# A change to a kernel

A Trainium2 kernel in Tile. Each change is traced through the code before it is run; then its result is given, and at the end why.

## The inputs

From the reference program:

~~~python
D_MODEL = 1024
BATCH = 1
SEQ = 1024
DEPTH = 2
CTX_LEN = 256
GRID_W = 64
HEAD_DIM = 64
D_MIX = D_MODEL
D_LRU = D_MIX // 2
LRU_BLOCKS = D_LRU // HEAD_DIM
LRU_BLOCK = D_LRU // LRU_BLOCKS
LRU_CONV_W = 4
LRU_PAD = (2, 1)
LRU_C = 8.0
GA_HEADS = D_MIX // 4 // HEAD_DIM
GA_KV = GA_HEADS // 2
WA_HEADS = D_MIX // 4 // HEAD_DIM
WA_KV = WA_HEADS // 2
WINDOW = 128
Q_BLOCK = 128
D_FF = 2816
FFN_CONV_W = 3
FFN_PAD = (1, 1)
ROPE_BASE = 10000.0
EPS = 1e-6
NEG_INF = -1e30
ATTN_SCALE = HEAD_DIM ** -0.5
IN_SPLITS = (D_LRU, D_LRU, GA_HEADS * HEAD_DIM, GA_KV * HEAD_DIM, GA_KV * HEAD_DIM,
             WA_HEADS * HEAD_DIM, WA_KV * HEAD_DIM, WA_KV * HEAD_DIM)
D_IN = sum(IN_SPLITS)
kernel_name = "hymba_style_rglru_gqa_swa_convffn_dit"
_drawn_inputs = setup_inputs
def setup_inputs(seed: int = 0) -> dict:
    key = jax.random.key(seed)
    ks = jax.random.split(key, 26)
    f32 = jnp.float32
    def nrm(k, shape, s):
        return jax.random.normal(k, shape, f32) * s
    u = jax.random.uniform(ks[12], (DEPTH, 2, D_LRU), f32, 0.9, 0.999)
    a0 = u ** (1.0 / LRU_C)
    lam = jnp.log(a0) - jnp.log1p(-a0)
    return {
        "x": nrm(ks[0], (BATCH, SEQ, D_MODEL), 1.0),
        "c": nrm(ks[1], (BATCH, D_MODEL), 1.0),
        "ctx": nrm(ks[2], (BATCH, CTX_LEN, D_MODEL), 1.0),
        "c_ctx": nrm(ks[3], (D_MODEL,), 1.0),
        "w_mod": nrm(ks[4], (DEPTH, D_MODEL, 6 * D_MODEL), 0.5 * D_MODEL ** -0.5),
        "b_mod": nrm(ks[5], (DEPTH, 6 * D_MODEL), 0.02),
        "norm1_g": 1.0 + nrm(ks[6], (DEPTH, D_MODEL), 0.05),
        "w_in": nrm(ks[7], (DEPTH, D_MODEL, D_IN), D_MODEL ** -0.5),
        "lru_conv_w": nrm(ks[8], (DEPTH, LRU_CONV_W, D_LRU), LRU_CONV_W ** -0.5),
        "lru_conv_b": nrm(ks[9], (DEPTH, D_LRU), 0.01),
        "lru_w_a": nrm(ks[10], (DEPTH, 2, LRU_BLOCKS, LRU_BLOCK, LRU_BLOCK), LRU_BLOCK ** -0.5),
        "lru_b_a": nrm(ks[11], (DEPTH, 2, D_LRU), 0.01),
        "lru_w_x": nrm(ks[13], (DEPTH, 2, LRU_BLOCKS, LRU_BLOCK, LRU_BLOCK), LRU_BLOCK ** -0.5),
        "lru_b_x": nrm(ks[14], (DEPTH, 2, D_LRU), 0.01),
        "lru_lam": lam,
        "ga_q_norm_g": 1.0 + nrm(ks[15], (DEPTH, HEAD_DIM), 0.05),
        "ga_k_norm_g": 1.0 + nrm(ks[16], (DEPTH, HEAD_DIM), 0.05),
        "wa_sink": nrm(ks[17], (DEPTH, WA_HEADS), 0.5),
        "w_out": nrm(ks[18], (DEPTH, D_MIX, D_MODEL), D_MIX ** -0.5),
        "norm2_g": 1.0 + nrm(ks[19], (DEPTH, D_MODEL), 0.05),
        "w_up": nrm(ks[20], (DEPTH, D_MODEL, 2 * D_FF), D_MODEL ** -0.5),
        "ffn_conv_w": nrm(ks[21], (DEPTH, FFN_CONV_W, 2 * D_FF), FFN_CONV_W ** -0.5),
        "ffn_conv_b": nrm(ks[22], (DEPTH, 2 * D_FF), 0.01),
        "w_down": nrm(ks[23], (DEPTH, D_FF, D_MODEL), D_FF ** -0.5),
        "final_norm_g": 1.0 + nrm(ks[24], (D_MODEL,), 0.05),
    }
def setup_inputs(seed=0):
    import zlib
    import numpy as np
    out = dict(_drawn_inputs(seed))
    spreads = {}
    factors = {'lru_b_a': 45.345,
     'lru_b_x': 24.375,
     'ga_q_norm_g': 8.0,
     'ga_k_norm_g': 8.0,
     'wa_sink': 64.0,
     'norm2_g': 3.007,
     'ffn_conv_b': 8.0}
    for name, (base, spread) in spreads.items():
        noise = np.random.default_rng([zlib.crc32(name.encode()), seed]).standard_normal(out[name].shape)
        drawn = base * np.exp(spread * noise) if base else spread * noise
        out[name] = jnp.asarray(drawn.astype(out[name].dtype))
    for name, factor in factors.items():
        out[name] = (out[name] * factor).astype(out[name].dtype)
    return out
~~~

## The kernel

This version passes the check below. Parts that the changes do not touch are left out, as marked.

~~~python
# ... lines 1 to 5 stand in the diff
from concourse import mybir
F32 = mybir.dt.float32
F32R = mybir.dt.float32r
BF16 = mybir.dt.bfloat16
AF = mybir.ActivationFunctionType
OP = mybir.AluOpType
AX = mybir.AxisListType
P = 128
D = 1024
KT = D // P
SEQ = 1024
CTX = 256
TOK = SEQ + CTX
DEPTH = 2
HD = 64
# ... lines 21 to 34 stand in the diff
    def take(self, name, shape, dtype=F32):
        t = self.b.sb(name, shape, dtype, self.base + self.at)
        n = int(np.prod(shape[1:])) * (2 if dtype == BF16 else 4)
        self.at += (n + 31) // 32 * 32
        assert self.at <= self.size, (name, self.at, self.size)
        return t
class Builder:
    def __init__(self, tc, io):
        self.tc, self.nc, self.io = tc, tc.nc, io
        self.n = 0
        self.ps_i = {}
    def sb(self, name, shape, dtype, off):
        self.n += 1
        return self.nc.alloc_sbuf_tensor_at(f"{name}_{self.n}", list(shape), dtype, offset=off).ap()
    def bank(self, ring):
        i = self.ps_i.get(ring, 0)
        self.ps_i[ring] = i + 1
        return self.banks[ring[i % len(ring)]]
    def act(self, out, in_, func=AF.Copy, **kw):
        return self.nc.scalar.activation(out, in_, func, **kw)
    def mm(self, out, lhsT, rhs, start, stop):
        return self.nc.tensor.matmul(out, lhsT, rhs, start=start, stop=stop)
    def tr(self, out, in_, n=P):
        return self.nc.tensor.transpose(out, in_, self.ident[:n, :n])
    def stt(self, out, in0, scalar, in1, op0, op1, eng=None):
        return (eng or self.nc.vector).scalar_tensor_tensor(out, in0, scalar, in1, op0=op0, op1=op1)
    def split(self, hi, lo, src, pool_lo=False):
        self.act(hi, src)
        if pool_lo:
            self.nc.gpsimd.tensor_tensor(lo, src, hi.bitcast(F32), op=OP.subtract)
        else:
            self.nc.vector.tensor_sub(lo, src, hi.bitcast(F32))
    def gemm(self, out, terms):
        n = len(terms) * 3
        i = 0
        for (wh, wl), (xh, xl) in terms:
            for a, b in ((wh, xh), (wh, xl), (wl, xh)):
                self.mm(out, a, b, i == 0, i == n - 1)
                i += 1
# ... lines 74 to 81 left out
        self.A0 = at; at += 40 * 2048
# ... lines 83 to 85 left out
        self.X0 = at
# ... lines 87 to 90 left out
    def wslot(self, off=None):
        if off is None:
            off = self.W0 + (self.w_i % 6) * 4096
            self.w_i += 1
        return self.sb("w", [P, 1024], F32R, off)
    def rawslot(self):
        t = self.sb("raw", [P, 1024], F32, self.R0 + (self.r_i % 2) * 4096)
        self.r_i += 1
        return t
    def weight(self, src, kk, n, offs=(None, None), pool_lo=True):
        raw = self.rawslot()
        self.nc.sync.dma_start(raw.rearrange("p (k n) -> p k n", k=kk), src)
        hi, lo = self.wslot(offs[0]), self.wslot(offs[1])
        self.split(hi, lo, raw, pool_lo=pool_lo)
        return hi.rearrange("p (k n) -> p k n", k=kk), lo.rearrange("p (k n) -> p k n", k=kk)
    def xtile(self, k, ch):
        if ch == "c":
            t = self.sb("ac", [P, 2, CTX], F32R, self.A0 + (32 + k) * 2048)
# ... lines 109 to 114 stand in the diff
        nc, io, rc = self.nc, self.io, self.rc
        cst = self.sb("cst", [P, 516 + 128], F32, self.X0)
        nc.sync.dma_start(cst, io["cst"])
        self.ident = rc.take("ident", [P, P])
# ... lines 119 to 125 left out
        self.ones = rc.take("ones", [P, 1])
# ... lines 127 to 130 left out
        self.pcol = [rc.take("pcol", [P, NROW]) for _ in range(DEPTH)]
        self.fcol = [rc.take("fcol", [P, 4, 44]) for _ in range(DEPTH)]
        self.mod = [rc.take("mod", [P, 6, 2, KT]) for _ in range(DEPTH)]
        self.gs = [rc.take("gs", [P, 2, 2, KT]) for _ in range(DEPTH)]
        self.cond = rc.take("cond", [P, KT, 32])
        self.lcol = rc.take("lcol", [P, DEPTH, 4, 8])
        self.qkg = [rc.take("qkg", [P, 2, HD]) for _ in range(DEPTH)]
# ... lines 138 to 166 stand in the diff
        nc, io = self.nc, self.io
        craw = self.sb("craw", [16, P], F32, self.X0 + 4096)
        nc.sync.dma_start(craw[0:8], io["c"][0].rearrange("(k p) -> k p", p=P))
        nc.sync.dma_start(craw[8:16], io["c_ctx"].rearrange("(k p) -> k p", p=P))
        ps = self.bank((6,))
# ... lines 172 to 178 stand in the diff
        rows = [(io["norm1_g"][l], O_N1, 8), (io["norm2_g"][l], O_N2, 8),
                (io["lru_conv_w"][l].rearrange("a b -> (a b)"), O_CW, 16),
                (io["lru_conv_b"][l], O_CB, 4),
                (io["lru_b_a"][l].rearrange("a b -> (a b)"), O_BA, 8),
                (io["lru_b_x"][l].rearrange("a b -> (a b)"), O_BX, 8),
                (io["lru_lam"][l].rearrange("a b -> (a b)"), O_LAM, 8),
# ... lines 185 to 195 stand in the diff
        ps = self.bank((6,))
# ... lines 197 to 205 stand in the diff
        nc.vector.tensor_scalar(lc[:, 0:2].rearrange("p a b -> p (a b)"), pc[:, O_BA:O_BA + 16], 0.5, None,
                                op0=OP.mult)
        lam = pc[:, O_LAM:O_LAM + 8]
        s = self.small[l]
        e, z, z2, t, r = (s[:, 8 * i:8 * i + 8] for i in range(5))
        nc.vector.tensor_scalar(t, lam, -1.0, None, op0=OP.mult)
        nc.vector.tensor_tensor(e, lam, t, op=OP.min)
        nc.vector.tensor_scalar(r, t, 0.0, None, op0=OP.max)
        self.act(e, e, AF.Exp)
        nc.vector.tensor_scalar(z, e, 2.0, None, op0=OP.add)
        nc.vector.reciprocal(z, z)
        nc.vector.tensor_tensor(z, z, e, op=OP.mult)
        nc.vector.tensor_tensor(z2, z, z, op=OP.mult)
        nc.vector.memset(t, 1.0 / 19.0)
        for n in range(17, 0, -2):
            nc.vector.tensor_tensor(t, t, z2, op=OP.mult)
            nc.vector.tensor_scalar(t, t, 1.0 / n, None, op0=OP.add)
        nc.vector.tensor_tensor(t, t, z, op=OP.mult)
        self.stt(t, t, 2.0, r, OP.mult, OP.add)
        nc.vector.tensor_scalar(lc[:, 2], t, 2.0, None, op0=OP.mult)
        nc.vector.tensor_scalar(lc[:, 3], t, -4.0, None, op0=OP.mult)
    def mod_step(self, l, step, raw=None):
        nc = self.nc
        j, k = divmod(step, KT)
        if raw is None:
            raw = self.rawslot()
        nc.sync.dma_start(raw, self.io["w_mod"][l][k * P:(k + 1) * P, j * D:(j + 1) * D])
        if k == 0:
            self.mod_ps = self.bank((7,))
        for g in range(4):
            self.nc.tensor.matmul(self.mod_ps[32 * g:32 * g + 32, :256], self.cond[:, k],
                                  raw[:, g * 256:(g + 1) * 256], start=(k == 0), stop=(k == KT - 1),
                                  tile_position=(0, 32 * g))
        if k < KT - 1:
            return
        s = self.sb("ms", [P, 256], F32, self.MS0)
        nc.vector.tensor_copy(s, self.mod_ps[:, :256])
        ps = self.bank((6,))
        for f in range(2):
            self.tr(ps[:, f * P:(f + 1) * P], s[:, f * P:(f + 1) * P])
        v = ps[:, :256].rearrange("p (f g c) -> p c g f", f=2, g=4)
        bm = self.pcol[l][:, O_BM + 8 * j:O_BM + 8 * j + 8].rearrange("p (g f) -> p g f", f=2)
        for c in range(2):
            nc.vector.tensor_tensor(self.mod[l][:, j, c].rearrange("p (g f) -> p g f", f=2), v[:, c], bm,
                                    op=OP.add)
        if j in (1, 4):
            w = 0 if j == 1 else 1
            g = self.pcol[l][:, (O_N1, O_N2)[w]:(O_N1, O_N2)[w] + 8]
            for c in range(2):
                self.stt(self.gs[l][:, w, c], self.mod[l][:, j, c], 1.0, g, OP.add, OP.mult)
    def rstd_from(self, out, v, t):
        nc = self.nc
        self.act(out, v, AF.Sqrt)
        nc.vector.reciprocal(out, out)
        nc.vector.tensor_tensor(t, out, out, op=OP.mult)
        nc.vector.tensor_tensor(t, t, v, op=OP.mult)
        nc.vector.tensor_scalar(t, t, -0.5, 1.5, op0=OP.mult, op1=OP.add)
        nc.vector.tensor_tensor(out, out, t, op=OP.mult)
# ... lines 264 to 285 stand in the diff
        self.rstd_from(y, v, t)
        return y
    def norm_apply(self, l, w, ch, x, y):
        nc = self.nc
        c0, n = CHUNKS[ch]
        c = 1 if ch == "c" else 0
        bc = self.bank((4, 5))
# ... lines 293 to 308 stand in the diff
        nc.gpsimd.memset(bd, 0.0)
        for a, name in ((0, "lru_w_a"), (1, "lru_w_x")):
            for o in range(2):
                for d in range(2):
# ... lines 313 to 326 stand in the diff
        if not gate:
            r = self.lru_raw(ct)
            p0 = PC if ch == "c" else PL + c0 - CTX
            self.act(r[:, p0:p0 + n], ps)
        else:
            self.act(self.lru_gate(ct)[:, c0:c0 + n], ps, AF.Gelu_apprx_tanh)
    def lslot(self, i, w=TOK):
        return self.sb("lru", [P, w], F32, self.X0 + i * 5120 + (32 if i else 0))
    def lru_raw(self, ct):
        if ct not in self.raws:
            r = self.raws[ct] = self.lslot(0, PAD)
            for a, b in ((0, 2), (258, 260), (1284, 1286)):
                self.nc.gpsimd.memset(r[:, a:b], 0.0)
        return self.raws[ct]
    def lru_gate(self, ct):
        if ct not in self.gates:
            self.gates[ct] = self.lslot(2)
        return self.gates[ct]
    def lru(self, l, ct):
        nc = self.nc
        need = l < DEPTH - 1
        pc, lc = self.pcol[l], self.lcol[:, l]
        r = self.raws[ct]
        u = self.lslot(1)
        cw = lambda i: pc[:, O_CW + 4 * i + ct:O_CW + 4 * i + ct + 1]
        for p0, c0, n in ((PC, 0, CTX), (PL, CTX, SEQ)):
            self.act(u[:, c0:c0 + n], r[:, p0:p0 + n], AF.Identity, bias=pc[:, O_CB + ct:O_CB + ct + 1],
                     scale=cw(2))
            for i, s in ((0, -2), (1, -1), (3, 1)):
                self.stt(u[:, c0:c0 + n], r[:, p0 + s:p0 + s + n], cw(i), u[:, c0:c0 + n], OP.mult, OP.add)
        hs = []
        for d in range(2):
            j = 4 * d + ct
            A, B, C = (self.lslot(3 + (self.lru_i + q) % 4) for q in range(3))
            self.lru_i += 3
            for dst, a in ((A, 0), (B, 1)):
                for ch in ("c", "A", "B"):
                    c0, n = CHUNKS[ch]
                    ps = self.bank((4, 5))
                    self.mm(ps[:, :n], self.bd[:, a, d, ct], u[:, c0:c0 + n], True, True)
                    self.act(dst[:, c0:c0 + n], ps[:, :n], AF.Tanh, scale=0.5, bias=lc[:, a, j:j + 1])
            self.act(C, A, AF.Tanh, scale=lc[:, 2, j:j + 1], bias=lc[:, 2, j:j + 1])
            self.act(A, A, AF.Exp, scale=lc[:, 3, j:j + 1], bias=lc[:, 3, j:j + 1])
            self.stt(C, A, 1.0, C, OP.add, OP.mult)
            nc.vector.tensor_scalar(A, C, -1.0, 1.0, op0=OP.mult, op1=OP.add)
            self.stt(C, A, 1.0, C, OP.add, OP.mult)
            self.act(C, C, AF.Sqrt, scale=0.25)
            self.stt(B, B, 1.0, u, OP.add, OP.mult)
            nc.vector.tensor_tensor(B, B, C, op=OP.mult)
            scan = nc.vector.tensor_tensor_scan
            if d == 0:
                scan(C, A, B, 0.0, OP.mult, OP.add)
            else:
                scan(C[:, :CTX][:, ::-1], A[:, :CTX][:, ::-1], B[:, :CTX][:, ::-1], 0.0, OP.mult, OP.add)
                scan(C[:, CTX:][:, ::-1], A[:, CTX:][:, ::-1], B[:, CTX:][:, ::-1], C[:, 0:1], OP.mult, OP.add)
            hs.append(C)
        c0 = 0 if need else CTX
        y = self.sb("ya", [P, TOK], F32, self.H0 + ct * 5120)
# ... lines 385 to 408 stand in the diff
        for grp in range(4):
            wp = [self.weight(win[:, 4 * q:4 * q + 4, 1024 + 256 * grp:1280 + 256 * grp], 4, 256,
                              pool_lo=False)
                  for q in range(2)]
            if grp == 3:
                self.attention_begin(l)
            for tt in range(10):
                if tt < 2 and not need and grp in (0, 2):
                    continue
                ch = "c" if tt < 2 else "A" if tt < 6 else "B"
                o = (tt if tt < 2 else (tt - 2) % 4) * P
                ps = self.bank((0, 1, 2, 3))[:, :256]
                i = 0
                for k in range(KT):
                    ah, al = (z[:, o:o + P] for z in x[ch][k])
                    wh, wl = (z[:, k % 4] for z in wp[k // 4])
                    for a, b in ((ah, wh), (ah, wl), (al, wh)):
                        self.mm(ps, a, b, i == 0, i == 23)
                        i += 1
                if grp == 0:
                    self.act(self.gq[tt // 5][:, tt % 5], ps)
                    if tt % 2:
                        next(fillers, None)
                elif grp == 1:
                    self.act(self.gk[:, tt], ps[:, :P])
                    self.act(self.gv[:, tt], ps[:, P:])
                else:
                    st = self.sb("st", [P, 256], F32, self.MS0 + 1024 * (tt % 2))
# ... lines 437 to 442 left out
        for _ in fillers:
            pass
    def rms_heads(self, l):
        nc = self.nc
        need = l < DEPTH - 1
# ... lines 448 to 452 left out
        for i, (x, nh, o, n) in enumerate(sets):
            m = n * nh
            sq = self.sb("sq", [P, 512], F32, self.RT + 2048 * (i % self.RN))
# ... lines 456 to 488 left out
    def kv_prep(self, g, K, V, idx):
# ... lines 490 to 495 left out
        for t, n in ((0, 4), (4, 4), (8, 2)):
            hl = self.tt2()[:, :n * P].rearrange("p (a b d) -> p a b d", a=n, b=2)
            src = K[:, t:t + n, g * HD:(g + 1) * HD]
# ... lines 499 to 515 left out
    def prologue(self, l, kind, g, q, ctxq, unit):
        nc = self.nc
        KA = unit["kv"][0]
        win = kind == "w"
# ... lines 520 to 523 left out
        Q = self.gq if kind == "g" else self.wq
        hl = self.tt2().rearrange("p (h b c d) -> p h b c d", h=2, b=2, c=2)
        for b in range(2):
            tt = b if ctxq else 2 + 2 * q + b
            src = Q[tt // 5][:, tt % 5, g * P:(g + 1) * P].rearrange("p (h d) -> p h d", h=2)
# ... lines 529 to 531 left out
        ps = self.bank((6,))
# ... lines 533 to 543 left out
        for h in range(2):
            for b in range(2):
# ... lines 546 to 550 left out
                else:
                    j = 2 * q + b
                    lo, hi = max(j - 1, 0), min(j + 1, 7)
# ... lines 554 to 580 left out
        ps = self.bank((6,))
# ... lines 582 to 586 left out
    def main(self, l, kind, g, q, ctxq, unit, mix, tick):
# ... lines 588 to 590 left out
        win = kind == "w"
# ... lines 592 to 602 left out
        O = self.bank((5,))
        nk = len(kts)
        for i, (kt, mk) in enumerate(kts):
            st = self.bank((0, 1, 2, 3))
            cols = slice(kt * P, (kt + 1) * P)
# ... lines 608 to 613 left out
            elif mk is not None:
                b, w = (1, 0) if mk == 1 else (0, 3)
                self.mm(sv[:, :, b], self.identb, self.masks[:, w].unsqueeze(1).to_broadcast([P, 2, P]), False, True)
            p = self.p_i % 4
            self.p_i += 1
            pf = self.sb("pf", [P, 512], F32, self.PP + 2048 * (3 * p))
            ph, pl = (self.sb("ph", [P, 512], F32R, self.PP + 2048 * (3 * p + 1 + z)) for z in range(2))
            self.act(pf, st, AF.Exp)
            if i % HI_M in HI_V:
# ... lines 623 to 629 stand in the diff
            one = Vt[:, kt * P:(kt + 1) * P]
            vl = Vt[:, 1280 + kt * HD:1280 + (kt + 1) * HD]
            self.mm(O, one, ph, i == 0, False)
            if i == 0 and win:
                for u in range(4):
                    self.mm(O[64:128, u * P:(u + 1) * P], unit["e"][:, u:u + 1].to_broadcast([P, HD]), self.ident,
                            False, False)
            self.mm(O[0:64], vl, ph, False, False)
            self.mm(O, one, pl, False, i == nk - 1)
            tick(nk - 1 - i)
        R = self.sb("R", [P, 256], F32, self.RY)
        y = self.sb("y", [P, 256], F32, self.RY + 1024)
# ... lines 642 to 650 stand in the diff
        self.split(hi[:, o:o + 256], lo[:, o:o + 256], y)
    def attention_begin(self, l):
        need = l < DEPTH - 1
        a = self.X0
# ... lines 655 to 671 left out
        self.preps = self.prep_all(l)
# ... lines 673 to 675 left out
    def prep_all(self, l):
        for un in self.units:
            kind, g, q, c = un
            idx = 2 * (kind == "w") + g
            if len(self.kvs) <= idx:
                K, V = (self.gk, self.gv) if kind == "g" else (self.wk, self.wv)
# ... lines 682 to 687 left out
    def attention(self, l, mix):
        units = self.units
        self.RT, self.RN = self.A0 + 30 * 2048, 2
        side = iter(())
        steps = 9
        def tick(left):
            i = self.cur
            next(side, None)
            if self.ready >= min(i + 3, len(units)):
                return
# ... lines 698 to 708 stand in the diff
            self.cur = i
            while self.ready <= i:
                next(self.preps)
                self.done = 0
# ... lines 713 to 720 left out
    def mix_lru(self, l, ct, mix):
        for ch in mix:
            c0, n = CHUNKS[ch]
            hi, lo = mix[ch][ct]
            self.split(hi, lo, self.ya[ct][:, c0:c0 + n])
    def load_window(self, l):
        nc = self.nc
        need = l < DEPTH - 1
        hs = lambda i, shape: self.sb("wq", shape, F32, self.H0 + i * 5120)
# ... lines 730 to 743 left out
    def out_proj(self, l, mix, chunks):
        nc, io = self.nc, self.io
        wout = io["w_out"][l].rearrange("(k p) n -> p k n", p=P)
        c0 = 0 if "c" in chunks else CTX
# ... lines 748 to 750 left out
        def one(n, ch, w):
            c0, m = CHUNKS[ch]
            ps = self.bank((0, 1, 2, 3))[:, :m]
            self.gemm(ps, [((w[0][:, k], w[1][:, k]), mix[ch][k]) for k in range(KT)])
            hv = self.h[n][:, c0:c0 + m]
            self.stt(hv, ps, self.mod[l][:, 2, 1 if ch == "c" else 0, n:n + 1], hv, OP.mult, OP.add)
# ... lines 757 to 763 left out
        for ch in chunks:
# ... lines 765 to 768 left out
    def ffn(self, l, x, chunks, fillers):
        nc, io = self.nc, self.io
        cs = "c" in chunks
        wup = io["w_up"][l].rearrange("(k p) n -> p k n", p=P)
        wdn = io["w_down"][l]
        fc = self.fcol[l]
        X = self.X0
        raws = [self.sb("fr", [P, PAD], F32, X + (4 + j) * 5152) for j in range(2)]
        for r in raws:
            for a, b in ((0, 2), (258, 260), (1284, 1286)):
                nc.gpsimd.memset(r[:, a:b], 0.0)
        a0 = PC if cs else PL
# ... lines 781 to 796 stand in the diff
            r = raws[z]
            self.act(c[:, a0:a1], r[:, a0:a1], AF.Identity, scale=fc[:, 1, t:t + 1], bias=fc[:, 3, t:t + 1])
            self.stt(c[:, a0:a1], r[:, a0 - 1:a1 - 1], fc[:, 0, t:t + 1], c[:, a0:a1], OP.mult, OP.add)
            self.stt(c[:, a0:a1], r[:, a0 + 1:a1 + 1], fc[:, 2, t:t + 1], c[:, a0:a1], OP.mult, OP.add)
            cv[j, z] = c[:, a0:a1]
            if z == 0:
                self.act(cv[j, 0], cv[j, 0], AF.Silu)
# ... lines 804 to 869 stand in the diff
        tc, nc, io = self.tc, self.nc, self.io
        pp = ctx.enter_context(tc.tile_pool(name="ps", bufs=1, space=bass.MemoryType.PSUM))
        self.banks = [pp.tile([P, 512], F32, name=f"bank{i}", tag=f"bank{i}") for i in range(8)]
        self.hsp = nc.dram_tensor("h_spill", [KT, P, TOK], F32).ap()
# ... lines 874 to 876 left out
        self.mr = [self.rc.take("mr", [P, 4, 2], F32R) for _ in range(3)]
        self.MS0 = self.rc.base + self.rc.at
        self.rc.at += 2048
# ... lines 880 to 903 stand in the diff
            fill = (self.mod_step(l + 1, s) for s in range(48)) if need else iter(())
            last = self.ffn(l, x, chunks, fill)
            if need:
                x = self.new_x(("A", "B", "c"))
                last(lambda ch: self.norm(l + 1, 0, ch, x[ch]))
            else:
                last(lambda ch: self.final(ch))
def host_constants():
# ... lines 912 to 922 left out
    row, col = (t // 64).astype(np.float32), (t % 64).astype(np.float32)
# ... lines 924 to 930 left out
def kernel(**inputs):
# ... lines 932 to 934 left out
    arrays, io = {}, {}
    for name, a in [(n, inputs[n]) for n in _INS] + list(host_constants().items()):
        a = np.ascontiguousarray(a)
        arrays[f"in_{name}"] = a
        io[name] = nc.dram_tensor(f"in_{name}", a.shape, mybir.dt.from_np(a.dtype), kind="ExternalInput").ap()
    io["out"] = nc.dram_tensor("out_0", (1, SEQ, D), F32, kind="ExternalOutput").ap()
# ... lines 941 to 944 left out
~~~

## The check

Each version is built for the chip and then run in the instruction-level simulator with its race detector on. The run must end, and the outputs must be finite and agree with the reference within bounds. A version can fail by a data race, a semaphore race, a deadlock, NaN or inf, wrong values, a read of memory that it has not written, or a refusal by the build. The simulator fills memory that was never written with NaN and refuses most reads of bytes that still belong to an earlier tile. Tile gives a tile its slot at its first write; tiles of one tag take their slots in the order in which the code first writes them, while other ready work may be reordered; a deadlock over slots is found when the kernel is built. The race detector takes semaphore waits and drains, with what follows from them, as order. Queue order serves between TensorE's matmuls and transposes, except in the row-tile case below; on another engine it does not order a compute instruction's write after an earlier compute instruction's read, whatever the distance. It also counts as data races, when nothing orders them, two engines on one PSUM bank and 32-partition quadrant, reads included; two matmuls from different row tiles of one tiling mode into one bank and quadrant; and two Pool instructions in which different Q7 cores both read or both write the same 16 partitions, the cores being counted from each operand's start partition. A wait on an engine's compute instruction covers its earlier compute instructions. Most reads of SBUF or PSUM bytes last written under another tensor's name are refused, padding included.

## Change 1, to the kernel above

~~~diff
--- before.py
+++ after.py
@@ -1,5 +1,6 @@
 import math
 from contextlib import ExitStack
+from itertools import chain
 import numpy as np
 import concourse.bass as bass
 import concourse.tile as tile
@@ -21,14 +22,15 @@
 DFF = 2816
 NH = DFF // P
 EPS = 1e-6
-CHUNKS = {"c": (0, CTX), "A": (CTX, 512), "B": (CTX + 512, 512)}
+CHUNKS = {"c": (0, CTX), "A": (CTX, 512), "B": (CTX + 512, 512), "B0": (CTX + 512, 256), "B1": (CTX + 768, 256)}
 PAD = 1288
 PC, PL = 2, 260
 NROW = 116
 O_N1, O_N2, O_CW, O_CB, O_BA, O_BX, O_LAM, O_BM, O_FG = 0, 8, 16, 32, 36, 44, 52, 60, 108
 SB0 = 16640
 SB_END = 229368
-HI_M, HI_V, LO_M, LO_V = 1,(),3,(0,)
+HI_M, HI_V, LO_M, LO_V = 1, (), 4, (0,)
+POOL_STAT = (3,)
 class Region:
     def __init__(self, b, base, size):
         self.b, self.base, self.size, self.at = b, base, size, 0
@@ -109,6 +111,10 @@
             return t[:, 0], t[:, 1]
         i = (0 if ch == "A" else 16) + 2 * k
         return tuple(self.sb("a", [P, 512], F32R, self.A0 + (i + j) * 2048) for j in range(2))
+    def xlo(self, k, ch):
+        if ch == "c":
+            return self.A0 + (32 + k) * 2048 + 1024
+        return self.A0 + ((0 if ch == "A" else 16) + 2 * k + 1) * 2048
     def new_x(self, chunks):
         return {ch: [self.xtile(k, ch) for k in range(KT)] for ch in chunks}
     def constants(self):
@@ -138,29 +144,25 @@
         self.sink = [rc.take("sink", [P, 4]) for _ in range(DEPTH)]
         self.small = [rc.take("small", [P, 60]) for _ in range(4)]
         self.mt = [rc.take("mt", [P, 32]) for _ in range(3)]
-    def load_x(self):
+    def load_x(self, ch):
         nc, io = self.nc, self.io
-        self.h = self.htiles()
-        src = [(io["ctx"][0], 0, 2), (io["x"][0], CTX, 4), (io["x"][0], CTX + 512, 4)]
-        ring = (0, 1, 2, 3)
-        i = 0
-        for ap, c0, nb in src:
-            r0 = c0 if c0 == 0 else c0 - CTX
-            toks = []
-            for b in range(nb):
-                t = self.sb("xt", [P, D], F32, self.A0 + ((c0 // P + b) % 10) * 4096)
-                nc.sync.dma_start(t, ap[r0 + b * P:r0 + (b + 1) * P, :])
-                toks.append(t)
-            for k in range(KT):
-                ps = self.bank(ring)
-                for b in range(nb):
-                    self.tr(ps[:, b * P:(b + 1) * P], toks[b][:, k * P:(k + 1) * P])
-                dst = self.h[k][:, c0:c0 + nb * P]
-                if i % 2:
-                    nc.vector.tensor_copy(dst, ps[:, :nb * P])
-                else:
-                    self.act(dst, ps[:, :nb * P])
-                i += 1
+        c0, n = CHUNKS[ch]
+        src = io["ctx"][0] if ch == "c" else io["x"][0, c0 - CTX:c0 - CTX + n]
+        o = self.A0 + {"A": 24, "B": 16, "c": 32}[ch] * 2048
+        toks = []
+        for b in range(n // P):
+            t = self.sb("xt", [P, D], F32, o + b * 4096)
+            nc.sync.dma_start(t, src[b * P:(b + 1) * P, :])
+            toks.append(t)
+        for k in range(KT):
+            ps = self.bank((0, 1, 2, 3) if ch == "A" else (4, 5))
+            for b, t in enumerate(toks):
+                self.tr(ps[:, b * P:(b + 1) * P], t[:, k * P:(k + 1) * P])
+            dst = self.h[k][:, c0:c0 + n]
+            if k % 2:
+                nc.vector.tensor_copy(dst, ps[:, :n])
+            else:
+                self.act(dst, ps[:, :n])
     def htiles(self):
         return [self.sb("h", [P, TOK], F32, self.H0 + k * 5120) for k in range(KT)]
     def params_early(self):
@@ -172,7 +174,7 @@
         self.tr(ps[:, :16], craw, 16)
         nc.vector.memset(self.cond, 0.0)
         self.act(self.cond[:, :, 0:2], ps[:, :16].rearrange("p (c k) -> p k c", c=2), AF.Silu)
-    def params(self, l):
+    def params_load(self, l):
         nc, io = self.nc, self.io
         o = self.X0 + 4608 + l * 2048
         ra = self.sb("ra", [NROW, P], F32, o)
@@ -185,11 +187,17 @@
                 (io["b_mod"][l], O_BM, 48), (io["final_norm_g"], O_FG, 8)]
         for src, r, n in rows:
             nc.sync.dma_start(ra[r:r + n], src.rearrange("(k p) -> k p", p=P))
+            yield
         rb = self.sb("rb", [88, 2, P], F32, o + 512)
         fw = io["ffn_conv_w"][l]
         nc.sync.dma_start(rb[:, 0], fw[0:2].rearrange("a (k p) -> (a k) p", p=P))
         nc.sync.dma_start(rb[0:44, 1], fw[2].rearrange("(k p) -> k p", p=P))
         nc.sync.dma_start(rb[44:88, 1], io["ffn_conv_b"][l].rearrange("(k p) -> k p", p=P))
+        yield
+        nc.sync.dma_start(self.qkg[l][:, 0], io["ga_q_norm_g"][l].partition_broadcast(P))
+        nc.sync.dma_start(self.qkg[l][:, 1], io["ga_k_norm_g"][l].partition_broadcast(P))
+        nc.sync.dma_start(self.sink[l], io["wa_sink"][l].partition_broadcast(P))
+        yield
         ps = self.bank((6,))
         self.tr(ps[:, :NROW], ra, NROW)
         nc.vector.tensor_copy(self.pcol[l], ps[:, :NROW])
@@ -197,9 +205,7 @@
         for j in range(2):
             self.tr(ps[:, j * 88:(j + 1) * 88], rb[:, j], 88)
         nc.vector.tensor_copy(self.fcol[l].rearrange("p a b -> p (a b)"), ps[:, :176])
-        nc.sync.dma_start(self.qkg[l][:, 0], io["ga_q_norm_g"][l].partition_broadcast(P))
-        nc.sync.dma_start(self.qkg[l][:, 1], io["ga_k_norm_g"][l].partition_broadcast(P))
-        nc.sync.dma_start(self.sink[l], io["wa_sink"][l].partition_broadcast(P))
+        yield
     def lru_cols(self, l):
         nc = self.nc
         pc, lc = self.pcol[l], self.lcol[:, l]
@@ -264,22 +270,24 @@
     def stats_add(self, ch, k):
         nc = self.nc
         c0, n = CHUNKS[ch]
-        acc = self.sb("acc", [P, 512], F32, self.T0)[:, :n]
         src = self.h[k][:, c0:c0 + n]
-        if k == 0:
+        if k < 2:
+            acc = self.sb("acc", [P, n], F32, self.T0 + 2048 * k)
             self.act(acc, src, AF.Square)
-            self.acc = acc
+            self.acc = [acc] if k == 0 else self.acc + [acc]
         else:
-            sq = self.sb("sq", [P, 512], F32, self.T0 + 2048 * (1 + k % 2))[:, :n]
+            z = k in POOL_STAT
+            sq = self.sb("sq", [P, n], F32, self.T0 + 2048 * (2 + k % 3))
             self.act(sq, src, AF.Square)
-            nc.vector.tensor_add(self.acc, self.acc, sq)
+            (nc.gpsimd if z else nc.vector).tensor_tensor(self.acc[z], self.acc[z], sq, op=OP.add)
     def stats_fin(self, ch):
         nc = self.nc
         n = CHUNKS[ch][1]
         nb = n // P
         ps = self.bank((6,))
         for b in range(nb):
-            self.mm(ps[:, b:b + 1], self.acc[:, b * P:(b + 1) * P], self.ones, True, True)
+            for z in range(2):
+                self.mm(ps[:, b:b + 1], self.acc[z][:, b * P:(b + 1) * P], self.ones, z == 0, z == 1)
         s = self.small[0 if ch == "A" else 1]
         v, y, t = s[:, 0:nb], s[:, 8:8 + nb], s[:, 16:16 + nb]
         nc.vector.tensor_scalar(v, ps[:, :nb], 1.0 / D, EPS, op0=OP.mult, op1=OP.add)
@@ -293,16 +301,23 @@
         for b in range(n // P):
             self.tr(bc[:, b * P:(b + 1) * P], y[:, b:b + 1].to_broadcast([P, P]))
         for k in range(KT):
-            t = self.sb("nt", [P, 512], F32, self.T0 + 2048 * (k % 3))[:, :n]
+            t = self.sb("nt", [P, n], F32, self.xlo(k, ch))
             sh = self.mod[l][:, 3 * w, c, k:k + 1]
             self.stt(t, self.h[k][:, c0:c0 + n], self.gs[l][:, w, c, k:k + 1], bc[:, :n], OP.mult, OP.mult)
             hi, lo = x[k]
+            if k in (2, 5):
+                self.act(t, t, AF.Identity, bias=sh)
+                self.act(hi, t)
+                nc.gpsimd.tensor_tensor(lo, t, hi.bitcast(F32), op=OP.subtract)
+                continue
             self.act(hi, t, AF.Identity, bias=sh)
             self.stt(lo, t, sh, hi.bitcast(F32), OP.add, OP.subtract)
-    def norm(self, l, w, ch, x):
+    def stats(self, ch):
         for k in range(KT):
             self.stats_add(ch, k)
-        self.norm_apply(l, w, ch, x, self.stats_fin(ch))
+        return self.stats_fin(ch)
+    def norm(self, l, w, ch, x):
+        self.norm_apply(l, w, ch, x, self.stats(ch))
     def load_bd(self, l):
         nc = self.nc
         bd = self.sb("bd", [P, 2, 2, 4, P], F32, self.H0 + 6 * 5120)
@@ -313,14 +328,11 @@
                     src = self.io[name][l, d].rearrange("(t o) c e -> o c t e", o=2)[o]
                     nc.sync.dma_start(bd[64 * o:64 * o + 64, a, d, :, 64 * o:64 * o + 64], src)
         self.bd = bd
-    def proj(self, l, cols, chunks, x, wcache, evac):
-        for ch in chunks:
-            c0, n = CHUNKS[ch]
-            for i in cols:
-                wh, wl = wcache[i]
-                ps = self.bank((0, 1, 2, 3))
-                self.gemm(ps[:, :n], [((wh[:, k], wl[:, k]), x[ch][k]) for k in range(KT)])
-                evac(i, ch, ps[:, :n])
+    def proj(self, l, i, ch, x, w, ring):
+        n = CHUNKS[ch][1]
+        ps = self.bank(ring)
+        self.gemm(ps[:, :n], [((w[0][:, k], w[1][:, k]), x[ch][k]) for k in range(KT)])
+        self.lru_evac(l, i, ch, ps[:, :n])
     def lru_evac(self, l, i, ch, ps):
         ct, gate = divmod(i, 2)
         c0, n = CHUNKS[ch]
@@ -385,24 +397,31 @@
         nc.vector.tensor_add(y[:, c0:], hs[0][:, c0:], hs[1][:, c0:])
         nc.vector.tensor_mul(y[:, c0:], y[:, c0:], self.gates[ct][:, c0:])
         self.ya[ct] = y
-    def in_proj(self, l, x, fillers):
+    def lru_weight(self, l, i):
+        win = self.io["w_in"][l].rearrange("(k p) n -> p k n", p=P)
+        c = (i % 2) * 512 + (i // 2) * P
+        return self.weight(win[:, :, c:c + P], 8, P)
+    def first_weights(self, l):
+        return {i: self.lru_weight(l, i) for i in range(3)}
+    def in_proj(self, l, x, wc, fillers):
         nc, io = self.nc, self.io
         need = l < DEPTH - 1
         win = io["w_in"][l].rearrange("(k p) n -> p k n", p=P)
         self.raws, self.gates, self.ya, self.lru_i = {}, {}, {}, 0
         self.load_bd(l)
-        evac = lambda i, ch, ps: self.lru_evac(l, i, ch, ps)
-        col = lambda i: (i % 2) * 512 + (i // 2) * P
-        wc = {}
-        groups = [(0, 1), (2, 3), (4, 5), (6, 7)]
-        for gi, cols in enumerate(groups):
-            for i in cols:
-                wc[i] = self.weight(win[:, :, col(i):col(i) + P], 8, P)
+        for ct in range(4):
             for ch in ("A", "B", "c"):
-                cc = [i for i in cols if need or ch != "c" or i % 2 == 0]
-                self.proj(l, cc, (ch,), x, wc, evac)
+                cols = [2 * ct, 2 * ct + 1]
+                if not need and ch == "c":
+                    cols.pop()
+                if ch == "A" and ct < 2:
+                    cols = ([0, 1, 2], [3])[ct]
+                for i in cols:
+                    if i not in wc:
+                        wc[i] = self.lru_weight(l, i)
+                    self.proj(l, i, ch, x, wc[i], (5,) if (ct, i) == (0, 2) else (0, 1, 2, 3))
                 next(fillers, None)
-            self.lru(l, cols[0] // 2)
+            self.lru(l, ct)
         hs = lambda i, shape: self.sb("gq", shape, F32, self.H0 + i * 5120)
         self.gq = [hs(4, [P, 5, 256]), hs(5, [P, 5, 256])]
         self.gk, self.gv = hs(6, [P, 10, P]), hs(7, [P, 10, P])
@@ -623,7 +642,7 @@
                 nc.vector.tensor_copy(ph, pf)
             else:
                 self.act(ph, pf)
-            if i % LO_M in LO_V:
+            if (i % 3 == 2 if win else i % 5 == 4):
                 nc.vector.tensor_sub(pl, pf, ph.bitcast(F32))
             else:
                 nc.gpsimd.tensor_tensor(pl, pf, ph.bitcast(F32), op=OP.subtract)
@@ -642,9 +661,10 @@
         self.act(R[0:64], O[64:128, 0:256])
         self.act(R[64:128], O[64:128, 256:512])
         self.act(y[64:128], O[0:64, 256:512])
-        nc.vector.reciprocal(R, R)
-        nc.vector.tensor_tensor(y[0:64], O[0:64, 0:256], R[0:64], op=OP.mult)
-        nc.vector.tensor_tensor(y[64:128], y[64:128], R[64:128], op=OP.mult)
+        self.act(y[0:64], O[0:64, 0:256])
+        for z in (R[:, :P], R[:, P:]):
+            nc.vector.reciprocal(z, z)
+        nc.vector.tensor_tensor(y, y, R, op=OP.mult)
         k = (4 if kind == "g" else 6) + g
         ch, o = ("c", 0) if ctxq else ("A", q * 256) if q < 2 else ("B", (q - 2) * 256)
         hi, lo = mix[ch][k]
@@ -698,11 +718,12 @@
             need = (i + 2 - self.ready) * steps - self.done
             if i + 2 < len(units) and units[i + 1][:2] != units[i][:2]:
                 need += 4
-            for _ in range(max(1, -(-need // (left + 1)))):
+            for _ in range(max(3, -(-need // (left + 1)))):
                 if self.ready >= min(i + 3, len(units)):
                     return
                 r = self.ready
-                next(self.preps, None)
+                with self.tc.high_priority(200):
+                    next(self.preps, None)
                 self.done = 0 if self.ready > r else self.done + 1
         self.done = 0
         for i, un in enumerate(units):
@@ -781,16 +802,34 @@
         a1 = PL + SEQ
         order = ("A", "B", "c") if cs else ("A", "B")
         ys, cv = {}, {}
+        def fetch(j, z):
+            if z < 2:
+                t = z * NH + j
+                return self.weight(wup[:, :, t * P:(t + 1) * P], 8, P)
+            raw = self.rawslot()
+            nc.sync.dma_start(raw, wdn[j * P:(j + 1) * P, :])
+            hi, lo = self.wslot(), self.wslot()
+            self.split(hi, lo, raw, pool_lo=True)
+            return hi, lo
+        stages = [(j, z) for j in range(NH) for z in (0, 1)]
+        for j in range(NH - 3):
+            stages.insert(3 * j + 4, (j, 2))
+        stages += [(j, 2) for j in range(NH - 3, NH)]
+        got = {}
+        def weights(j, z):
+            i = stages.index((j, z))
+            for s in stages[i:i + 2]:
+                if s not in got:
+                    got[s] = fetch(*s)
+            return got[j, z]
         def up(j, z):
-            t = z * NH + j
-            wh, wl = self.weight(wup[:, :, t * P:(t + 1) * P], 8, P)
+            wh, wl = weights(j, z)
             for ch in order:
                 c0, n = CHUNKS[ch]
                 ps = self.bank((0, 1, 2, 3))[:, :n]
                 self.gemm(ps, [((wh[:, k], wl[:, k]), x[ch][k]) for k in range(KT)])
                 p0 = PC if ch == "c" else PL + c0 - CTX
                 self.act(raws[z][:, p0:p0 + n], ps)
-            next(fillers, None)
         def conv(j, z):
             t = z * NH + j
             c = self.sb("cv", [P, PAD], F32, X + (6 + z) * 5152)
@@ -804,66 +843,71 @@
                 return
             g = cv[j, 0]
             nc.vector.tensor_mul(g, g, cv[j, 1])
-            yh, yl = (self.sb("y", [P, PAD], F32R, X + (2 * (j % 2) + q) * 5152) for q in range(2))
+            yo = X + 2 * (j % 2) * 5152 if j < NH - 1 else self.A0 + 32 * 2048
+            yh, yl = (self.sb("y", [P, PAD], F32R, yo + q * 5152) for q in range(2))
             self.split(yh[:, a0:a1], yl[:, a0:a1], g)
             ys[j] = (yh, yl)
-        def down(j, after=None):
-            raw = self.rawslot()
-            nc.sync.dma_start(raw, wdn[j * P:(j + 1) * P, :])
-            hi, lo = self.wslot(), self.wslot()
-            self.split(hi, lo, raw, pool_lo=True)
+        def add(ps, n, ch):
+            c0, m = CHUNKS[ch]
+            hv = self.h[n][:, c0:c0 + m]
+            self.stt(hv, ps, self.mod[l][:, 5, 1 if ch == "c" else 0, n:n + 1], hv, OP.mult, OP.add)
+        def term(j, n, ch):
+            c0, m = CHUNKS[ch]
+            p0 = PC if ch == "c" else PL + c0 - CTX
+            hi, lo = got[j, 2]
             yh, yl = ys[j]
-            def one(n, ch):
-                c0, m = CHUNKS[ch]
-                p0 = PC if ch == "c" else PL + c0 - CTX
-                ps = self.bank((4, 5, 6) if after is None else (4, 5))[:, :m]
-                w = hi[:, n * P:(n + 1) * P], lo[:, n * P:(n + 1) * P]
-                self.gemm(ps, [(w, (yh[:, p0:p0 + m], yl[:, p0:p0 + m]))])
-                hv = self.h[n][:, c0:c0 + m]
-                self.stt(hv, ps, self.mod[l][:, 5, 1 if ch == "c" else 0, n:n + 1], hv, OP.mult, OP.add)
-            if after is None:
+            return (hi[:, n * P:(n + 1) * P], lo[:, n * P:(n + 1) * P]), (yh[:, p0:p0 + m], yl[:, p0:p0 + m])
+        def down(js, parts, ring, after=None):
+            for j in js:
+                weights(j, 2)
+            for ch in parts:
                 for n in range(KT):
-                    for ch in order:
-                        one(n, ch)
-            else:
-                for ch in order:
-                    for n in range(KT):
-                        one(n, ch)
+                    ps = self.bank(ring)[:, :CHUNKS[ch][1]]
+                    self.gemm(ps, [term(j, n, ch) for j in js])
+                    add(ps, n, ch)
+                if after is not None:
                     after(ch)
         for j in range(NH):
             up(j, 0)
             conv(j, 0)
             up(j, 1)
-            if j > 0:
-                down(j - 1)
-            conv(j, 1)
-            if j > NH - 6:
-                next(fillers, None)
-        for _ in fillers:
-            pass
-        return lambda after: down(NH - 1, after)
+            if j == NH - 1:
+                conv(j, 1)
+            if 0 < j < NH - 2:
+                for _ in range(2):
+                    next(fillers, None)
+                down((j - 1,), order, (4, 5, 6))
+            if j == NH - 2:
+                for _ in fillers:
+                    pass
+            if j < NH - 1:
+                conv(j, 1)
+        down((NH - 3,), order, (0, 1, 2, 3, 4, 5))
+        return lambda after: down((NH - 2, NH - 1), order if cs else ("A", "B0", "B1"), (0, 1, 2, 3), after)
     def final(self, ch):
         nc = self.nc
         c0, n = CHUNKS[ch]
-        for k in range(KT):
-            self.stats_add(ch, k)
-        y = self.stats_fin(ch)
+        t0 = c0 // P - 2
         fg = self.pcol[0]
         hg = []
         for k in range(KT):
-            t = self.sb("hg", [P, 512], F32, self.A0 + 2048 * (k + (0 if ch == "A" else 8)))
+            self.stats_add(ch, k)
+            t = self.sb("hg", [P, 512], F32, self.A0 + 2048 * (k + (0 if ch == "A" else 8)) + (1024 if ch == "B1" else 0))
+            t = t[:, :n]
             self.act(t, self.h[k][:, c0:c0 + n], AF.Copy, scale=fg[:, O_FG + k:O_FG + k + 1])
             hg.append(t)
-        for b in range(n // P):
-            o = self.sb("ot", [P, D], F32, self.A0 + 2048 * (16 + 2 * (b + (0 if ch == "A" else 4))))
-            for half in range(2):
-                ps = self.bank((0, 1, 2, 3))
+        pss = {}
+        for half in range(2):
+            for b in range(n // P):
+                ps = pss[b, half] = self.bank((4, 5, 7))
                 for q in range(4):
                     self.tr(ps[:, q * P:(q + 1) * P], hg[4 * half + q][:, b * P:(b + 1) * P])
-                if half:
-                    self.act(o[:, 512:], ps, AF.Copy, scale=y[:, b:b + 1])
-                else:
-                    nc.vector.tensor_scalar(o[:, :512], ps, y[:, b:b + 1], None, op0=OP.mult)
+                o = self.sb("ot", [P, D], F32, self.A0 + 2048 * (16 + 2 * (t0 + b)))
+                self.act(o[:, half * 512:half * 512 + 512], ps)
+        y = self.stats_fin(ch)
+        for b in range(n // P):
+            o = self.sb("ot", [P, D], F32, self.A0 + 2048 * (16 + 2 * (t0 + b)))
+            nc.vector.tensor_scalar(o, o, y[:, b:b + 1], None, op0=OP.mult)
             r0 = c0 - CTX + b * P
             nc.sync.dma_start(self.io["out"][0, r0:r0 + P, :], o)
     def build(self, ctx):
@@ -880,24 +924,38 @@
         assert self.rc.at <= self.rc.size, self.rc.at
         self.T0 = self.X0 + 30944
         self.params_early()
-        self.load_x()
+        self.h = self.htiles()
+        self.load_x("A")
+        y = self.stats("A")
+        loads = chain(self.params_load(0), self.params_load(1))
+        for s in range(16):
+            if s == 7:
+                for _ in range(4):
+                    next(loads, None)
+            next(loads, None)
+            next(loads, None)
+            self.mod_step(0, s, self.sb("mraw", [P, 1024], F32, self.X0 + 8704 + 4096 * (s % 5)))
+        for _ in loads:
+            pass
+        first = self.first_weights(0)
+        x = self.new_x(("A", "B", "c"))
+        self.norm_apply(0, 0, "A", x["A"], y)
+        self.load_x("B")
+        self.norm(0, 0, "B", x["B"])
+        self.load_x("c")
+        self.norm(0, 0, "c", x["c"])
         nc.sync.dma_start(self.rope.rearrange("p t a d -> p t (a d)"), io["rope"].rearrange("(t p) d -> p t d", p=P))
-        self.params(0)
-        for s in range(16):
-            self.mod_step(0, s, self.sb("mraw", [P, 1024], F32, self.X0 + 8704 + 4096 * (s % 5)))
         self.lru_cols(0)
-        self.params(1)
         self.lru_cols(1)
-        x = self.new_x(("A", "B", "c"))
-        for ch in ("A", "B", "c"):
-            self.norm(0, 0, ch, x[ch])
         for l in range(DEPTH):
             need = l < DEPTH - 1
             chunks = ("A", "B", "c") if need else ("A", "B")
             c0 = 0 if need else CTX
+            if l:
+                first = self.first_weights(l)
             for k in range(KT):
                 nc.sync.dma_start(self.hsp[k][:, c0:], self.h[k][:, c0:])
-            self.in_proj(l, x, (self.mod_step(0, s) for s in range(16, 48)) if l == 0 else iter(()))
+            self.in_proj(l, x, first, (self.mod_step(0, s) for s in range(16, 48)) if l == 0 else iter(()))
             mix = self.new_x(chunks)
             self.attention(l, mix)
             x = self.out_proj(l, mix, chunks)
~~~

### Trace

1. Hunks in order.
- Import of `chain`; new chunks B0 (768, 256) and B1 (1024, 256); `POOL_STAT`.
- `xlo`: address of the `lo` tile of x.
- `load_x` per chunk: `xt` at A0 slots 24, 16, 32 (2048 bytes each); banks 0-3 or 4, 5.
- `params_load` becomes a generator; bank 6.
- `stats_add`, `stats_fin`: two accumulators, T0 slots 0-4, one GpSimd add, two-matmul groups in bank 6.
- `norm_apply`: `nt` moves onto `xlo`; GpSimd subtract for k 2, 5.
- `proj`, `in_proj`: prefetched weights, bank 5.
- `main`: engine choice for `pl`; epilogue on bank 5.
- `tick`: priority.
- `ffn`: prefetch, filler placement, `yo`, `down` rings.
- `final`: chunks B0, B1; banks 4, 5, 7; `ot`.
- `build`: new order.

2. `norm_apply`. `t = self.sb("nt", [P, n], F32, self.xlo(k, ch))` gives A0 + (2k+1)·2048 for A and A0 + (32+k)·2048 + 1024 for c, the bytes of `lo`. `self.stt(lo, t, ...)` reads `nt`, last written as `nt`, and writes the same elements as `a`. Later matmuls read `lo`, last written as `lo`. For c, `hi` fills the first 1024 bytes only. The GpSimd form has all operands in SBUF from partition 0. Names and bytes agree.

3. `load_x`. A uses slots 24-31, read only by its own transposes, before x["B"] (16-31) is written. B uses 16-23: transposed into `h`, then overwritten by `norm(0, 0, "B")`. c uses 32-35, and then x["c"] takes 32-39. x["A"] at 0-15 is untouched. Each `xt` is written by its DMA before `self.tr` reads it.

4. `stats_add`. k=0, 1 write `acc` at slots 0, 1. k=2..7 write `sq` at slots 4, 2, 3, 4, 2, 3. `self.acc[z]` with z True is index 1, at k=3 only. The sum covers all eight k: `acc[0]` has 0, 2, 4-7 and `acc[1]` has 1, 3. In `stats_fin` each column's group, `z == 0, z == 1`, closes before the next start clears the bits, and data stays. Does T0 growth hit live data? T0 = X0+30944, five slots end at X0+41184. `cv` at X+6·5152 = 30912 and 36064 ends at 41216, so the range lies in space the passing `ffn` already occupies, and the last `conv` has been consumed before `after` runs. `mraw` ends at 8704+20480 = 29184, below T0. What `out_proj` keeps in X0 stands in left-out lines.

5. `params_load` pacing. Nine rows give yields 1-9, `rb` is 10, `qkg` 11, and the `pcol`/`fcol` transposes run on call 12. Steps s=0..5 make two calls each, so call 12 falls at s=5. `mod_step` first reads `self.pcol[0]` at s=7 (k = 7). Layer 1 is calls 13-24: s=6 gives 14, s=7 gives 20, s=9 gives 24. Bank 6 uses are whole write-then-read sequences, and y from `stats("A")` sits in `small[0]`, read by `norm_apply` before `lru_cols(0)` overwrites it.

6. Weight ring, six slots, two per weight. `first_weights` holds w0, w1, w2. ct=0, A: cols 0, 1, 2; B and c: 0, 1. ct=1, A: w3 replaces w0, which is dead; B, c use w2, w3. ct=2: w4 replaces w1, w5 replaces w2, both dead. Does evac of i=2 clash with ct 0? `lru_evac` does `ct, gate = divmod(2, 2)` = (1, 0), so `r = self.lru_raw(1)`, and `lru_raw` allocates `self.lslot(0, PAD)` for every ct: X0 + 0, a new name `lru_n` at the same bytes as `raws[0]`.

7. Follow it. Order at ct=0, ch A: i=0 creates `raws[0]`, memsets pads (0,2), (258,260), (1284,1286) and writes columns 260-771. i=1 writes the gate at `lslot(2)`. i=2 creates `raws[1]` over the same bytes, memsets the same pads, and `self.act(r[:, p0:p0 + n], ps)` writes columns 260-771 with ct 1's projection. Then B and c write `raws[0]` columns 772-1283 and 2-257. `self.lru(0, 0)` reads `r = self.raws[0]`: the first `act` reads 2-257, its own bytes; the next `self.stt` with s = -2 reads `r[:, 0:256]`, whose columns 0-1 were last written by the memset under the name of `raws[1]`. The check refuses most reads of bytes last written under another tensor's name, padding included, and this `self.stt` read is one of them. Columns 260-771 also hold `raws[1]` data when the latent part is read. This happens on every schedule that keeps the written order, in layer 0.

8. Could it surface as a race first? The memsets of both tensors are GpSimd writes to the same bytes, and the evac writes are both ScalarE. The passing code overlays `lslot(0)` across ct and `h` with `bd` with no manual wait, which needs Tile to track by address; under that tracking these writes are ordered. The tracking rule itself is not printed, so a race stays possible but is not shown. Were the read allowed, ct 0 would convolve ct 1's chunk A: finite wrong values.

9. `main` epilogue. All four reads of `O` are now ScalarE, followed by SBUF-only vector work with both inputs at partition 0. `R` is fully written before the two `reciprocal` halves.

10. `ffn` stages. Inserts give (0,0), (0,1), (1,0), (1,1), (0,2), (2,0), (2,1), (1,2), and so on, which matches use order; prefetch is one ahead, and a slot is replaced three fetches later, so the current weight survives. Tail: (18,2) goes to index 58, after (19,1), then (20,0), (20,1), (21,0), (21,1), (19,2), (20,2), (21,2). The last `down` holds (20,2), (21,2) together. `ys[19]` at parity 1 lives until `down((19,))`, and `ys[21]` moves to A0 slot 32 to spare it. In layer 0, `ys[21]` spans 2·5152 bytes over slots 32-37, after `up(21, 1)` has read x["c"]; `norm` of c rewrites them only after chunk c of `down`. Fillers drain at j=20, bank 7 is free of `down` rings, and `mod[l+1]` is complete before `last`.

11. `final`. t0 = 0, 4, 6; `ot` at slots 16-31, disjoint from `hg` (0-15) and `ys[21]`. But `o = self.sb("ot", ...)` is called once per half and again in the last loop, and `sb` appends a fresh `self.n` each time. `nc.vector.tensor_scalar(o, o, ...)` reads under a third name bytes written under two others: the same refusal, at the end of the run.

12. Weighing. Nothing printed points to a build refusal; `high_priority` is a builder call the Trainium skill does not cover. The first certain fault is step 7: `lru(0, 0)` reads `raws[0]` bytes overwritten as `raws[1]`. Step 11 is of the same class and later. The forecast is a refused read of another tensor's data, with a race or wrong values as the lesser alternatives.

Verdict before the run: it reads memory that it has not written, or goes out of bounds (chance of passing: 3 in 100).

### Result

The version read memory that it had not written, or went out of bounds.

~~~text
RuntimeError: Attempt to read data for sbuf tensor lru_172_781 (id: 177) accessed memory that's potentially conflicting with
  - lru_174_836 (line 50, 
~~~

## Trying a fix

Step 7 found this fault: lru_172 is raws[0], lru_173 its gate, lru_174 raws[1]; the message is cut after line 50. Giving raws[1] bytes disjoint from raws[0] lets the early projection stay. Step 11 names the same slip in `ot`, mended with one handle per tile.

~~~diff
--- before.py
+++ after.py
@@ -347,5 +347,5 @@
     def lru_raw(self, ct):
         if ct not in self.raws:
-            r = self.raws[ct] = self.lslot(0, PAD)
+            r = self.raws[ct] = self.lslot(7 if ct == 1 else 0, PAD)
             for a, b in ((0, 2), (258, 260), (1284, 1286)):
                 self.nc.gpsimd.memset(r[:, a:b], 0.0)
@@ -897,4 +897,5 @@
             self.act(t, self.h[k][:, c0:c0 + n], AF.Copy, scale=fg[:, O_FG + k:O_FG + k + 1])
             hg.append(t)
+        ots = [self.sb("ot", [P, D], F32, self.A0 + 2048 * (16 + 2 * (t0 + b))) for b in range(n // P)]
         pss = {}
         for half in range(2):
@@ -903,9 +904,8 @@
                 for q in range(4):
                     self.tr(ps[:, q * P:(q + 1) * P], hg[4 * half + q][:, b * P:(b + 1) * P])
-                o = self.sb("ot", [P, D], F32, self.A0 + 2048 * (16 + 2 * (t0 + b)))
-                self.act(o[:, half * 512:half * 512 + 512], ps)
+                self.act(ots[b][:, half * 512:half * 512 + 512], ps)
         y = self.stats_fin(ch)
         for b in range(n // P):
-            o = self.sb("ot", [P, D], F32, self.A0 + 2048 * (16 + 2 * (t0 + b)))
+            o = ots[b]
             nc.vector.tensor_scalar(o, o, y[:, b:b + 1], None, op0=OP.mult)
             r0 = c0 - CTX + b * P
~~~

Slot 7 spans X0+35872 to X0+41024: above slot 6, and inside the range that ends at X0+41216, where `cv` already lies. The accumulators at T0 are dead by then. In `final` each `ot` is written and read under one name. The risk left is a tile in left-out lines that is live there during `in_proj`, or a race that the early stop hid; both look less likely than a pass. Chance of passing: 82 in 100.

The patched version passed the check.

The run confirms that slot 7 is usable for `raws[1]` and that one `ot` handle per tile is accepted; the patched version was not run on a chip. The slot patch cures the overwrite and keeps the early projection, giving up 5152 bytes. That no left-out line keeps live data there was a guess, which the pass supports. Neither hunk was tested alone. Evacuating column 2 between the convolution's reads and the gate matmuls on banks 4 and 5 would be another place to try.

## Why change 1 failed

The code's rule decides it: `lru_raw` allocates `self.lslot(0, PAD)` for every `ct`, so a group may be evacuated only after the previous group's raw has been read. The passing kernel was protected because `self.lru(l, cols[0] // 2)` came before the next group's evacuation.

A chip would be harmed: by the code, ct 0 would convolve ct 1's chunk A projection (not run).

The `ot` slip is one of names only: its bytes and their order are the same with one handle, so mending it changes what the check sees and not the output. Its refusal was never reached.

The trace in hindsight. Steps 6 and 7 decided it, and the pass with `raws[1]` on bytes of its own bears them out.

The first result settles the doubts of steps 8 and 12: no race and no build refusal came first. It does not show whether the pad read `r[:, 0:256]` or the latent read was the one refused.

Step 4 rested on left-out `out_proj` lines, step 8 on an inferred tracking by address, and step 12 on unprinted behaviour of `high_priority`; the patched version passes with all three in place.

To carry over. When a change pulls a later group's projection ahead in a loop, follow its evacuation to the destination address and check that the current group's last read of that fixed slot comes first, or that the two groups have separate bytes. With an allocator that numbers each call, check also that a buffer is read under the name that wrote it.
